# A change to a kernel

A Trainium2 kernel in raw Bass. Each change is traced through the code before it is run; then its result is given, and at the end why.

## The inputs

From the reference program:

~~~python
D_MODEL = 1024
BATCH = 1
SEQ = 512
DEPTH = 2
CHUNK = 64
Q_BLOCK = 128
N_A_LAYERS = DEPTH // 2
N_B_LAYERS = DEPTH - N_A_LAYERS
RWKV_HEAD = 64
RWKV_HEADS = D_MODEL // RWKV_HEAD
DECAY_LORA = 64
ICLR_LORA = 64
GATE_LORA = 160
LNX_EPS = 64e-5
MLA_HEADS = 16
QK_NOPE = 64
QK_ROPE = 32
V_HEAD = 64
Q_LORA = 384
KV_LORA = 256
ROPE_THETA = 10000.0
NEG_INF = -1e30
D_FF = 2816
CONV_W = 3
NORM_EPS = 1e-6
DEPTH_2 = 1
POOL_WIDTH = 512
POOL_WINDOWS = (2, 4, 8, 16)
N_POOL_GROUPS = len(POOL_WINDOWS)
POOL_GROUP = POOL_WIDTH // N_POOL_GROUPS
N_Q_HEADS = 8
N_KV_HEADS = 2
HEAD_DIM = 64
Q_GROUP = N_Q_HEADS // N_KV_HEADS
Q_WIDTH = N_Q_HEADS * HEAD_DIM
KV_WIDTH = N_KV_HEADS * HEAD_DIM
WINDOW = 128
BLOCK = 128
N_BRANCHES = 2
IN_WIDTH = POOL_WIDTH + Q_WIDTH + 2 * KV_WIDTH + N_BRANCHES * D_MODEL
D_FF_2 = ((8 * D_MODEL + 3 * 256 - 1) // (3 * 256)) * 256
EPS = 1e-6
_drawn_inputs = setup_inputs
def setup_inputs(seed=0):
    out = dict(first_inputs(seed))
    for name, value in second_inputs(seed + 1).items():
        if name != "x":
            out[name + "_2"] = value
    return out
def setup_inputs(seed=0):
    import zlib
    import numpy as np
    out = dict(_drawn_inputs(seed))
    spreads = {}
    factors = {'ffn_conv_b': 6.281,
     'a_w1': 8.0,
     'a_w2': 8.0,
     'norm_mix_2': 4.552,
     'pool_scale_2': 5.578,
     'sink_2': 64.0,
     'norm_ffn_2': 2.993}
    for name, (base, spread) in spreads.items():
        noise = np.random.default_rng([zlib.crc32(name.encode()), seed]).standard_normal(out[name].shape)
        drawn = base * np.exp(spread * noise) if base else spread * noise
        out[name] = __import__('jax').numpy.asarray(drawn.astype(out[name].dtype))
    for name, factor in factors.items():
        out[name] = (out[name] * factor).astype(out[name].dtype)
    return out
~~~

## The kernel

This version passes the check below. Parts that the changes do not touch are left out, as marked.

~~~python
from contextlib import ExitStack
import numpy as np
import concourse.bass as bass
from concourse import mybir
F32 = mybir.dt.float32
F32R = mybir.dt.float32r
ALU = mybir.AluOpType
ACT = mybir.ActivationFunctionType
AX = mybir.AxisListType
P = 128
T = 512
D = 1024
DT = D // P
TT = T // P
HEAD = 64
# ... lines 16 to 32 left out
PAD = 8
# ... lines 34 to 36 left out
    at, out = 0, {}
# ... lines 38 to 67 left out
def phase_list():
# ... lines 69 to 73 left out
    ffn("f0")
    out += [("kvd", 3, (8,) * 4), ("qd", 3, (8,) * 4), ("vt", 2, (8,) * 4), ("heads", 3 * PAIRS, (3,) * 4),
            ("o_w", 8, (8,) * 4)]
    ffn("f1")
    out += [("in", 10, (8,) * 4), ("gpool", 8, (8,) * 4), ("bpool", 8, (4,) * 4), ("attn", 16, (8, 4, 8, 4)),
            ("out", 8, (8,) * 4)]
    ffn("f2")
    return out
PHASES = phase_list()
ORDER = [p[0] for p in PHASES]
UNITS = {p[0]: p[1] for p in PHASES}
KS = {p[0]: p[2] for p in PHASES}
BY_SLOT = ("attn",)
STRAIGHT = ("r", "kl", "w_o", "in", "vt", "heads", "gpool", "bpool")
FENCES = ("kl",)
FLAT = [(name, u) for name in ORDER for u in range(UNITS[name])]
# ... lines 90 to 97 left out
START = starts()
FOLLOWS = dict(zip(ORDER, ORDER[1:] + ["end"]))
NORM_AT = {}
_first = 0
for _i, (_name, _n) in enumerate([("n_mix", 8), ("n_wo", 8), ("n_f0", 8), ("n_f0out", 8), ("n_mla", 8), ("n_ckv", 2),
                                  ("n_cq", 3), ("n_ow", 8), ("n_f1", 8), ("n_f1out", 8), ("n_in", 8), ("n_f2", 8),
# ... lines 104 to 110 stand in the diff
    SQ_USED_AT[_name] = _first
    _first += 0 if _name in SUMMED else _n - 1
NORMED_AT, _first = {}, 0
# ... lines 114 to 120 stand in the diff
    _first += 0 if _name in LATE_NORM else _n
RESID_AT = {"w_o": 0, "f0": 8, "o_w": 16, "f1": 24}
HIDDEN_AT = {"f0": 0, "f1": FT, "f2": 2 * FT}
MIXES = {"r": (0, 0, "b"), "k": (1, 1, "a"), "w1": (2, 3, "b"), "a1": (3, 4, "b"), "g1": (4, 5, "b")}
# ... lines 125 to 134 left out
def fill2_step(v, last=False):
    at = [f for f, (w, _) in enumerate(FILL2) if w == v][-1 if last else 0]
    return next(g for g in range(STEPS2) if fill2_before(g + 1) > at)
def unit2(v):
    name, u = UNITS2[v]
    return u % SLOTS, START[name][u % SLOTS] + u // SLOTS
def head_unit(u):
    return u % SLOTS, START["heads"][u % SLOTS] + u // SLOTS
WIDE = 3
FIRST_AHEAD = ((), (4,), (), (5,))
def over_units(eng, name, body, ahead=None, peel=0, wide=False):
    n, first = UNITS[name], START[name]
    def one(i, r):
        if ahead is not None and wide and isinstance(i, int) and i == 0:
            for u in FIRST_AHEAD[r]:
                ahead_of(ahead, FLAT.index((name, u)))
        elif ahead is not None:
            v = r + LEAD
            ahead(name, i + v // SLOTS, v % SLOTS, first[v % SLOTS] + i + v // SLOTS)
        body(i, r, first[r] + i)
    main = 0 if name in STRAIGHT else max(n - (LEAD if ahead is not None else 0), 0) // SLOTS
    for i in range(peel):
        for r in range(SLOTS):
            one(i, r)
    if main > 1:
        with eng.Fori(peel, main) as i:
            for r in range(SLOTS):
                one(i, r)
    elif main == 1:
        for r in range(SLOTS):
            one(0, r)
    for u in range(SLOTS * main, n):
        if ahead is not None and wide and u < SLOTS:
            for later in FIRST_AHEAD[u]:
                ahead_of(ahead, FLAT.index((name, later)))
        elif ahead is not None:
            g = FLAT.index((name, u)) + LEAD
            if g < len(FLAT) and (FLAT[g][0] == name or name not in FENCES):
                ahead_of(ahead, g)
        body(u // SLOTS, u % SLOTS, first[u % SLOTS] + u // SLOTS)
def ahead_of(ahead, g):
    name, u = FLAT[g]
    ahead(name, u // SLOTS, u % SLOTS, START[name][u % SLOTS] + u // SLOTS)
# ... lines 178 to 180 left out
def build(nc, dram, out_d):
    with ExitStack() as ctx:
# ... lines 183 to 187 left out
        def at(name, shape, offset, dt=F32):
            return nc.alloc_sbuf_tensor_at(name, list(shape), dt, offset=offset)
        ROW = T * 4
        X0, M0, A0, B0, R0, W0 = (place(n) for n in (8 * ROW, 8 * ROW + 32, 16 * ROW, 16 * ROW, 16 * ROW, 24 * ROW))
        x = at("x", [P, DT, T], X0)
        m = at("m", [P, DT, T], M0)
        opnd = {n: (at(f"{n}_hi", [P, DT, T], o, F32R), at(f"{n}_lo", [P, DT, T], o + 8 * ROW, F32R))
# ... lines 195 to 208 left out
        RSTD0 = place(ROW)
        rstd = at("rstd", [P, T], RSTD0)
        G0 = place(ROW + 32)
        G1 = place(ROW)
# ... lines 213 to 253 left out
        assert kept_rows["free"].pop(0) + ROW == kept_rows["free"].pop(0)
# ... lines 255 to 259 left out
        decay = at("decay", [P, NCH, CHUNK + 1], G0)
        lora2 = at("lora2", [P, 3, P], G1)
        tvec = at("tvec", [P, len(TILE_VECS) + 1], place(32))
        down_kv, down_q = at("down_kv", [P, 2, T], M0), at("down_q", [P, 3, T], A0)
        cq = (at("cq_hi", [P, 3, T], R0, F32R), at("cq_lo", [P, 3, T], R0 + 3 * ROW, F32R))
        ckv = (at("ckv_hi", [P, 2, T], R0 + 6 * ROW, F32R), at("ckv_lo", [P, 2, T], R0 + 8 * ROW, F32R))
        kf = [[at(f"kf{e}{p}", [P, T], R0 + (10 + 2 * e + p) * ROW) for p in range(2)] for e in range(2)]
        qf = [[at(f"qf{e}{p}", [P, T], (R0, B0)[e] + (14 + p) * ROW) for p in range(2)] for e in range(2)]
        v_all = [at(f"v_all{n}", [P, TT, T], M0 + 4 * n * ROW) for n in range(2)]
        prob = [at(f"prob{i}", [P, T], B0 + i * ROW) for i in range(4)]
        prob_t = [at(f"prob_t{p}", [P, TT, P], B0 + (4 + p) * ROW) for p in range(2)]
        o_tok = at("o_tok", [P, 8, HEAD], B0 + 6 * ROW)
        stat = at("stat", [P, 64], place(256))
        ends = at("ends", [P, NCH, 1], place(32))
        ZW = T + 2 * PAD
        R1 = R0 + 6 * ROW + 4 * ZW * 4
        q2, k2, v2 = at("q2", [P, 4, T], R0), at("k2", [P, T], R0 + 4 * ROW), at("v2", [P, T], R0 + 5 * ROW)
        z2 = at("z2", [P, 4, ZW], R0 + 6 * ROW)
        pool_w = at("pool_w", [P, 4, P], R1)
        win = [at(f"win{i}", [P, ZW], R1 + ROW + ZW * 4 * i) for i in range(2)]
        S2 = R1 + ROW + 2 * ZW * 4
        assert S2 + 3 * 1536 <= R0 + 16 * ROW
        s2 = [at(f"s2{i}", [P, 3 * P], o) for i, o in enumerate((S2, S2 + 1536, S2 + 3072, SQ0))]
        p2t = [at(f"p2t{p}", [P, 3, P], o) for p, o in enumerate((SQ0 + ROW, STD0))]
        v2n, o2_tok, dev2 = at("v2n", [P, TT, P], RSTD0), at("o2_tok", [P, 8, HEAD], G0), at("dev2", [P, T], G1)
        yp = (at("yp_hi", [P, 4, T], B0, F32R), at("yp_lo", [P, 4, T], B0 + 4 * ROW, F32R))
        ya = (at("ya_hi", [P, 4, T], B0 + 8 * ROW, F32R), at("ya_lo", [P, 4, T], B0 + 12 * ROW, F32R))
        gates = [at(f"gates{i}", [P, T], (G0, G1)[i]) for i in range(2)]
        assert cursor[0] <= 229344, cursor[0]
        bank = [ctx.enter_context(nc.psum_tensor(f"bank{b}", [P, T], F32)) for b in range(8)]
        def signals(text):
            return [ctx.enter_context(nc.semaphore(n)) for n in text.split()]
        w_loaded, w_high, w_split, unit_done, bank_free = (
            [ctx.enter_context(nc.semaphore(f"{n}{s}")) for s in range(SLOTS)]
            for n in ("w_loaded", "w_high", "w_split", "unit_done", "bank_free"))
# ... lines 295 to 322 left out
        (pool_loaded, pool_win, pool_dev, pool_done, pool_tmp, pool_high, pool_low, v2_done, v2_ready, s2_done,
         s2_biased, max2, bias2_ready, exp2_done, sink2_done, o2_step, p2t_done, p2t_ready, o2_done, ot2_done,
         ya_high, ya_low, gate_ready, mix_b, merged_tmp, merged_high) = signals(
# ... lines 326 to 337 left out
        def kl_evacuated(eng, u):
            eng.wait_ge(bank_free[u % SLOTS], START["kl"][u % SLOTS] + u // SLOTS + 1)
        def fixed_wait(eng):
            eng.wait_ge(const_loaded, 32)
        def wait_evacuated(eng, name):
            for s in range(SLOTS):
                eng.wait_ge(bank_free[s], START[FOLLOWS[name]][s])
        def read_down(act, name, dst, r):
            act.wait_ge(unit_done[r], START[name][r] + 1)
            act.activation(dst[:, r, :], bank[r][:, :], ACT.Copy).then_inc(bank_free[r], 1)
# ... lines 348 to 365 left out
        def _(sp):
# ... lines 367 to 398 left out
            for r in range(2):
                sp.wait_ge(unit_done[r], START["kl"][r] + 3)
# ... lines 401 to 423 left out
            wait_evacuated(sp, "f1dn2")
# ... lines 425 to 434 left out
        def _(pool):
            for j in range(DT):
                for lv in range(1, LEVELS + 1):
                    for p in range(2):
                        if lv == 1:
                            pool.wait_ge(masked, j * 8 + (SCORES.index((p, 0)) + 1))
# ... lines 441 to 452 left out
            for n, name in enumerate(SUMMED):
                i, first, _ = NORM_AT[name]
                for j in range(1, ON_POOL):
# ... lines 456 to 458 left out
                    elif n:
                        pool.wait_ge(sum_ready, NORM_AT[SUMMED[n - 1]][0] + 1)
# ... lines 461 to 464 left out
        def _(act):
            def high(name, i, r, c):
                n = tiles_of(name, i, r)
                act.wait_ge(w_loaded[r], (c + 1) * 16)
                act.wait_ge(unit_done[r], c)
                act.activation(w_hi[r][:, 0:n, :], raw[r][:, 0:n, :], ACT.Copy).then_inc(w_high[r], 1)
            def square(name, source, j):
                i, first, n = NORM_AT[name]
                if j >= 2 and name in SUMMED:
                    act.wait_ge(pool_summed, SUMMED.index(name) * (ON_POOL - 1) + max(j - 2, 1))
# ... lines 475 to 484 left out
            def norm(name, source, ready):
                for j in range(NORM_AT[name][2]):
                    ready(j)
                    square(name, source, j)
                root_mean(name)
# ... lines 490 to 493 left out
            def late_norm(name, tag, ready):
                for j in range(DT):
                    ready(j)
                    gained(tag, j)
                    square(name, lambda j: x[:, j, :], j)
                root_mean(name)
            def square_units(phase, name, source, read=None, tag=None, then=None):
                def body(i, r, c):
                    if read is not None:
                        act.wait_ge(unit_done[r], c + 1)
                        read(i, r).then_inc(bank_free[r], 1)
                    act.wait_ge(bank_free[r], c + 1)
                    square(name, source, SLOTS * i + r)
                    if tag is not None:
                        gained(tag, SLOTS * i + r)
                over_units(act, phase, body, high)
                if then is not None:
                    ahead_of(high, FLAT.index((then, 0)) + 2)
                root_mean(name)
                if then is not None:
                    ahead_of(high, FLAT.index((then, 0)) + 3)
            def normed(name, dst):
                first, n = NORMED_AT[name]
                for j in range(n):
                    act.wait_ge(normed_tmp, SCALED_AT[name] + j + 1)
                    act.activation(dst[0][:, j, :], tmp[j % 2][:, :], ACT.Copy).then_inc(normed_high, 1)
            def x_updated(name):
                return lambda j: act.wait_ge(x_ready, RESID_AT[name] + j + 1)
            def mix_base_of(phase, j, par):
                act.activation(sq[par][:, :], tile(hp, j, 1, T + 1), ACT.Copy,
                               scale=column(omu, MIXES[phase][1] * DT, j)).then_inc(mix_base, 1)
            def mix_high_of(phase, j, par):
                q, _, dst = MIXES[phase]
                act.wait_ge(mix_tmp, j + (q * DT + 1))
                act.activation(tile(opnd[dst][0], j), tmp[par][:, :], ACT.Copy).then_inc(mix_high, 1)
# ... lines 529 to 540 left out
            def read_out(name, write, mix=None):
                def body(i, r, c):
                    act.wait_ge(unit_done[r], c + 1)
# ... lines 544 to 550 left out
            norm("n_mix", lambda j: x[:, j, :], lambda j: act.wait_ge(x_loaded, 16 * DT))
# ... lines 552 to 565 left out
            def read_kl(i, r, c):
                u = SLOTS * i + r
                act.wait_ge(unit_done[r], c + 1)
                if KL[u] == "k":
                    n = KL[:u].count("k")
                    act.activation(k_t[:, n, :], bank[r][:, :], ACT.Copy).then_inc(bank_free[r], 1)
                else:
                    rows, dst, kind = {3: (slice(0, 64), lora_wa, ACT.Tanh), 7: (slice(64, P), lora_wa, ACT.Copy),
                                       10: (slice(0, P), lora_g0, ACT.Sigmoid),
                                       11: (slice(0, G_REST), lora_g1, ACT.Sigmoid)}[u]
                    act.activation(dst[rows, :], bank[r][rows, :], kind).then_inc(bank_free[r], 1)
# ... lines 577 to 586 left out
            def prep_inputs(q):
                act.wait_ge(lora_loaded, q * 32 + 32)
                act.activation(k_sq[:, :], tile(k_t, q), ACT.Square, scale=tv("k_k")).then_inc(ksq_ready, 1)
            def v_copy(q):
                act.wait_ge(v_done, q + 1)
                act.activation(v_s[:, :], bank[V_BANK][:, :], ACT.Copy).then_inc(vs_ready, 1)
# ... lines 593 to 595 left out
            def prep_decay_sigmoid(q):
                act.wait_ge(lora_done, q * 3 + 1)
                act.activation(sig_w[:, :], bank[lora_bank(q)][:, :], ACT.Sigmoid, bias=tv("w0")).then_inc(sigw_ready, 1)
            def prep_rate_sigmoid(q):
                act.wait_ge(lora_done, q * 3 + 2)
                act.activation(a_gate[:, :], bank[rate_bank(q)][:, :], ACT.Sigmoid, bias=tv("a0")).then_inc(agate_ready, 1)
            def prep_decay(q, first=False):
# ... lines 603 to 606 left out
                act.activation(decay[:, :, 1:CHUNK + 1], c3, ACT.Exp, scale=-DECAY_C).then_inc(decay_ready, 1)
                act.activation(inv_decay[:, :], cum[:, :], ACT.Exp, scale=DECAY_C).then_inc(invdec_ready, 1)
                act.wait_ge(lora_done, q * 3 + 3)
                act.activation(tile(z_t, q), bank[lora_bank(q)][:, :], ACT.Copy).then_inc(ggate_ready, 1)
            def natural_copy(q, n):
                b, dst = ((0, a_nat), (1, b_nat), (2, k_nat), (3, v_nat))[n]
# ... lines 613 to 615 left out
            def unit_diagonals(q):
                if q:
                    act.wait_ge(wu_done, q * 2)
                for p in range(2):
                    act.activation(inv_t[p][:, :, :], const("ident_half").unsqueeze(1).broadcast_to([P, TT, HEAD]),
                                   ACT.Copy).then_inc(near_ready, 1)
# ... lines 622 to 636 left out
            def split_high(j):
                act.wait_ge(scored, DT * 8)
                act.wait_ge(tile_done, j + 1)
                act.activation(opnd["a"][0][:, j, :], z_t[:, j, :], ACT.Copy).then_inc(z_high, 1)
            def core(j, ahead=True):
                for lv in range(1, LEVELS + 1):
                    for p in range(2):
                        act.wait_ge(z_done, j * 2 * LEVELS + (2 * (lv - 1) + p + 1))
                        act.activation(prod[p][:, :, :], bank[4 - 4 * p][:, 0:TT * HEAD].rearrange("p (c n) -> p c n", c=TT),
                                       ACT.Copy).then_inc(prod_ready, 1)
# ... lines 647 to 696 left out
            for u in range(UNITS["w_o"]):
# ... lines 698 to 702 left out
                act.wait_ge(unit_done[r], c + 1)
                act.activation(m[:, u, :], bank[WO_BANK[u]][:, :], ACT.Copy).then_inc(bank_free[r], 1)
# ... lines 705 to 709 left out
            def ffn(tag):
                for p, kt in enumerate(PARTS):
                    hidden = HIDDEN_AT[tag] + sum(PARTS[:p])
                    def gate_up(i, r, c):
                        h = 2 * i + (hidden + r // 2)
                        if r % 2 == 0:
# ... lines 716 to 719 left out
                            else:
# ... lines 721 to 723 left out
                                act.activation(gconv[:, :], gpad[:, 2:T + 2], ACT.Identity,
                                               scale=column(vecs, base + 2, 4 * ft), bias=column(vecs, base + 3, 4 * ft))\
# ... lines 726 to 734 left out
                    wide = tag != "f2" and p == 0
# ... lines 736 to 747 left out
            norm("n_ckv", lambda j: down_kv[:, j, :], lambda j: act.wait_ge(bank_free[j], START["kvd"][j] + 1))
            normed("ckv", ckv)
            over_units(act, "qd", lambda i, r, c: read_down(act, "qd", down_q, r), high)
            norm("n_cq", lambda j: down_q[:, j, :], lambda j: act.wait_ge(bank_free[j], START["qd"][j] + 1))
            def read_v(n):
                for e, c in enumerate(V_ORDER):
                    act.wait_ge(*((vt_done, n * (TT - 1) + e + 1) if e < TT - 1 else (unit_done[n], START["vt"][n] + 1)))
# ... lines 755 to 764 left out
            def keys(i):
                r, c = head_unit(3 * i)
                act.wait_ge(unit_done[r], c + 1)
                if i >= 2:
                    act.wait_ge(s_done, 8 * (i - 1))
                act.activation(kf[i % 2][0][0:NOPE, :], bank[i % 2][0:NOPE, :], ACT.Copy).then_inc(k_ready, 1)
                act.activation(kf[i % 2][1][0:NOPE, :], bank[i % 2][NOPE:P, :], ACT.Copy).then_inc(bank_free[r], 1)
            def queries(i):
                r, c = head_unit(3 * i + 1)
                act.wait_ge(unit_done[r], c + 1)
                if i >= 2:
                    act.wait_ge(s_done, 8 * (i - 1))
                act.activation(qf[i % 2][0][0:NOPE, :], bank[1 - i % 2][0:NOPE, :], ACT.Copy).then_inc(q_nope, 1)
                act.activation(qf[i % 2][1][0:NOPE, :], bank[1 - i % 2][NOPE:P, :], ACT.Copy).then_inc(bank_free[r], 1)
            def exp(g):
                t, n = g % 8, score_width(g % 8)
                act.wait_ge(bias_ready, g + 1)
                act.activation(prob[g % 4][:, 0:n], bank[4 + g % 2][:, 0:n], ACT.Exp, scale=MLA_SCALE,
                               bias=stat[:, 8 + t:9 + t], accum_out=sums_of(g // 8)[:, t:t + 1]).then_inc(exp_done, 1)
            def turned_copy(g):
                n = g % 8 // 2 + 1
                act.wait_ge(pt_done, g + 1)
                act.activation(prob_t[g % 2][:, 0:n, :], bank[6 + g % 2][:, 0:n * P].rearrange("p (c n) -> p c n", c=n),
                               ACT.Copy).then_inc(pt_ready, 1)
            def output_high(i):
                act.wait_ge(ot_done, i + 1)
                act.activation(opnd["a"][0][:, i, :], bank[3][:, :], ACT.Copy).then_inc(o_high, 1)
# ... lines 792 to 798 left out
            for g in range(8 * PAIRS):
# ... lines 800 to 804 left out
                elif t == 1 and i + 1 < PAIRS:
# ... lines 806 to 809 left out
                elif t == 3:
                    if i:
                        output_high(i - 1)
                    head_high(3 * i + 8)
                elif t == 5:
                    head_high(3 * i + 9)
            output_high(PAIRS - 1)
            square_units("o_w", "n_ow", lambda j: m[:, j, :],
# ... lines 818 to 826 stand in the diff
                act.activation(tmp[0][:, :], bank[4 + 2 * (g % 2)][:, :], ACT.Copy, scale=vec("pool_scale", g))\
                    .then_inc(pool_tmp, 1)
                act.wait_ge(pool_tmp, g + 1)
                act.activation(yp[0][:, g, :], tmp[0][:, :], ACT.Copy).then_inc(pool_high, 1)
            def read_in(i, r, c):
                u = SLOTS * i + r
                if u >= 6:
                    pool_copy(u - 6)
                if u == 9:
# ... lines 836 to 849 stand in the diff
                act.activation(s2[g % 4][:, 0:w], s2[g % 4][:, 0:w], ACT.Exp, bias=negmax2(g // 8)[:, t:t + 1],
                               accum_out=sums2(g // 8)[:, t:t + 1]).then_inc(exp2_done, 1)
            def turned_copy2(g):
                w = width2(g % 8)
                act.wait_ge(p2t_done, g + 1)
                act.activation(p2t[g % 2][:, 0:w, :], bank[4 + g % 2][:, 0:w * P].rearrange("p (c n) -> p c n", c=w),
                               ACT.Copy).then_inc(p2t_ready, 1)
            def sink_exps(j):
                act.wait_ge(o2_step, 4 * j + 1)
                act.activation(sink_exp, sink_exp, ACT.Exp).then_inc(sink2_done, 1)
            def output2_high(j):
                act.wait_ge(ot2_done, j + 1)
                act.activation(ya[0][:, j, :], bank[7][:, :], ACT.Copy).then_inc(ya_high, 1)
            def gate_logits(v):
                r, c = unit2(v)
                act.wait_ge(unit_done[r], c + 1)
                act.activation(m[:, v, :], bank[v % 2][:, :], ACT.Copy).then_inc(bank_free[r], 1)
            def gate_sigmoids(n):
                r, c = unit2(4 * n + 3)
                act.wait_ge(bank_free[r], c + 1)
                act.activation(m[:, 4 * n:4 * n + 4, :], m[:, 4 * n:4 * n + 4, :], ACT.Sigmoid).then_inc(gate_ready, 1)
            exp2(0)
            exp2(1)
            for g in range(STEPS2):
                j, t = g // 8, g % 8
                turned_copy2(g)
                if g + 2 < STEPS2:
                    exp2(g + 2)
                if t == 6:
                    sink_exps(j)
                if t == 3 and j:
                    output2_high(j - 1)
                for v in range(len(UNITS2)):
                    if fill2_step(v) == g:
                        ahead_of(high, FLAT.index(("gpool", 0)) + v + LEAD)
                    if v < 8 and fill2_step(v, True) + 1 == g:
                        gate_logits(v)
                        if v % 4 == 3:
                            gate_sigmoids(v // 4)
            output2_high(3)
            def gate_attn(i, r, c):
                n = 2 * i + r // 2
                if r % 2 == 0:
                    act.wait_ge(unit_done[r], c + 1)
                    act.wait_ge(bank_free[r + 1], i + START["attn"][r + 1])
                    act.activation(gates[r // 2][:, :], bank[r][:, :], ACT.Sigmoid).then_inc(bank_free[r], 1)
                else:
                    act.wait_ge(merged_tmp, n + 1)
                    act.activation(tile(opnd["c"][0], n), tmp[r // 2][:, :], ACT.Copy).then_inc(merged_high, 1)
            over_units(act, "attn", gate_attn, high)
            square_units("out", "n_f2", lambda j: x[:, j, :], tag="f2")
            ffn("f2")
            square_units("f2dn2", "n_final", lambda j: x[:, j, :])
        @block.vector
        def _(dve):
            def low(name, i, r, c):
                n = tiles_of(name, i, r)
                dve.wait_ge(w_high[r], c + 1)
                dve.wait_ge(unit_done[r], c)
                dve.tensor_tensor(w_lo[r][:, 0:n, :], raw[r][:, 0:n, :], w_hi[r][:, 0:n, :].bitcast(F32),
                                  ALU.subtract).then_inc(w_split[r], 1)
            def root(name):
                i = NORM_AT[name][0]
                dve.wait_ge(std_ready, i + 1)
                dve.reciprocal(rstd[:, :], std[:, :]).then_inc(rstd_ready, 1)
                dve.wait_ge(rstd_ready, i + 1)
            def gained_low(name, j):
                vecs_at, first = LATE_NORM[name]
                dve.wait_ge(normed_high, NORMED_AT[name][0] + j + 1)
                dve.scalar_tensor_tensor(opnd["a"][1][:, j, :], x[:, j, :], vec(vecs_at, first + j),
                                         opnd["a"][0][:, j, :].bitcast(F32), ALU.mult, ALU.subtract)\
                    .then_inc(normed_low, 1)
            def residual(name, gain, tag=None):
                for j in range(DT):
                    k = RESID_AT[name] + j
                    dve.scalar_tensor_tensor(tmp[j % 2][:, :], m[:, j, :], vec(gain[0], gain[1] + j), rstd[:, :],
                                             ALU.mult, ALU.mult).then_inc(resid_tmp, 1)
                    dve.wait_ge(resid_tmp, k + 1)
                    dve.tensor_tensor(x[:, j, :], x[:, j, :], tmp[j % 2][:, :], ALU.add).then_inc(x_ready, 1)
                    if tag and j:
                        gained_low(tag, j - 1)
                if tag:
                    gained_low(tag, DT - 1)
            def normed(name, src, gain, dst):
                first, n = NORMED_AT[name]
                def scale(j):
                    dve.scalar_tensor_tensor(tmp[j % 2][:, :], src(j), vec(gain[0], gain[1] + j), rstd[:, :],
                                             ALU.mult, ALU.mult).then_inc(normed_tmp, 1)
                if first:
                    dve.wait_ge(normed_low, first)
                scale(0)
                for j in range(n):
                    if j + 1 < n:
                        if j >= 1:
                            dve.wait_ge(normed_low, first + j)
                        scale(j + 1)
                    dve.wait_ge(normed_high, first + j + 1)
                    dve.tensor_tensor(dst[1][:, j, :], tmp[j % 2][:, :], dst[0][:, j, :].bitcast(F32),
                                      ALU.subtract).then_inc(normed_low, 1)
# ... lines 949 to 953 left out
            def mix_low_of(phase, j, par):
                q, _, dst = MIXES[phase]
# ... lines 956 to 989 left out
                dve.scalar_tensor_tensor(hp[:, j, 1:T + 1], x[:, j, :], vec("norm_g", j), rstd[:, :],
                                         ALU.mult, ALU.mult).then_inc(h_ready, 1)
# ... lines 992 to 1079 left out
            def masks(q):
# ... lines 1081 to 1084 left out
                for i, (p, n) in enumerate(SCORES):
                    dst, mask = ((ab, "strict"), (rb, "incl"), (ak, "strict"), (rk, "incl"))[n]
                    dve.wait_ge(scored, q * 8 + (i + 1))
                    dve.tensor_tensor(dst[p][:, :, :], halves_of(score_bank(p, n)), each(mask), ALU.mult).then_inc(masked, 1)
# ... lines 1089 to 1233 left out
            def ffn(tag):
                for p, kt in enumerate(PARTS):
                    hidden = HIDDEN_AT[tag] + sum(PARTS[:p])
                    def gate_up(i, r, c):
                        h = 2 * i + (hidden + r // 2)
                        if r % 2 == 0:
                            dve.wait_ge(unit_done[r], c + 1)
# ... lines 1241 to 1257 left out
                        else:
                            dve.wait_ge(gate_act, h + 1)
                            dve.tensor_tensor(gact[0][:, :], gact[0][:, :], rstd[:, :], ALU.mult).then_inc(act_scaled, 1)
                            dve.wait_ge(unit_done[r], c + 1)
# ... lines 1262 to 1269 left out
                    def read_down_proj(i, r, c):
                        t = SLOTS * i + r
                        dst = tile(x if tag == "f2" else m, t)
                        dve.wait_ge(unit_done[r], c + 1)
                        if p == 0 and tag != "f2":
                            dve.tensor_copy(dst, bank[r][:, :]).then_inc(bank_free[r], 1)
# ... lines 1276 to 1278 left out
                    wide = tag != "f2" and p == 0
# ... lines 1280 to 1284 left out
            def x_tile(j):
# ... lines 1286 to 1300 left out
            def kvd(i, r, c):
                if r != 2:
                    return
                dve.wait_ge(unit_done[r], c + 1)
# ... lines 1305 to 1331 left out
            def rope_terms(i):
                r, c = head_unit(3 * i + 2)
                dve.wait_ge(unit_done[r], c + 1)
# ... lines 1335 to 1351 left out
            def output_low(i):
                dve.wait_ge(o_high, i + 1)
                dve.tensor_tensor(opnd["a"][1][:, i, :], bank[3][:, :], opnd["a"][0][:, i, :].bitcast(F32),
# ... lines 1355 to 1364 left out
            for g in range(8 * PAIRS):
# ... lines 1366 to 1370 left out
                elif t == 2:
                    head_low(3 * i + 7)
                elif t == 3:
# ... lines 1374 to 1376 left out
                elif t == 4 and i + 1 < PAIRS:
                    rope_terms(i + 1)
                elif t == 5:
# ... lines 1380 to 1384 left out
            over_units(dve, "o_w", lambda i, r, c: None, low)
            ahead_of(low, FLAT.index(("f1gu0", 0)) + 2)
            root("n_ow")
            residual("o_w", ("norm_g", 40), "f1")
            ahead_of(low, FLAT.index(("f1gu0", 0)) + 3)
            root("n_f1")
# ... lines 1391 to 1400 stand in the diff
            def stepped(ins):
                ins.then_inc(pool_win, 1)
                pool_steps[0] += 1
            def pool_deviation(g):
                w = POOL_W[g]
                dve.wait_ge(bank_free[g], START["in"][g] + 1)
                dve.wait_ge(zeroed, 5)
                src, length, k = z2[:, g, :], ZW, 1
                while k < w:
                    dst = win[pool_steps[0] % 2]
                    stepped(dve.tensor_tensor(dst[:, 0:length - k], src[:, 0:length - k], src[:, k:length], ALU.add))
                    dve.wait_ge(pool_win, pool_steps[0])
                    src, length, k = dst, length - k, 2 * k
                o = PAD - w // 2
                if g:
                    dve.wait_ge(pool_done, g)
                stepped(dve.tensor_scalar(dev2[:, :], src[:, o:o + T], 1.0 / w, None, ALU.mult))
                dve.wait_ge(pool_win, pool_steps[0])
                for e, lo in enumerate((0, T - PAD)):
                    a = (2 * g + e) * PAD
                    stepped(dve.tensor_tensor(dev2[:, lo:lo + PAD], src[:, o + lo:o + lo + PAD],
                                              const("inv_count", lo=a, hi=a + PAD), ALU.mult))
                dve.wait_ge(pool_win, pool_steps[0])
# ... lines 1424 to 1434 stand in the diff
                w, off0 = (hi - lo) * P, (lo - t // 2 + 1) * P
                buf = s2[g % 4]
                if g >= 4:
                    dve.wait_ge(p2t_done, g - 3)
# ... lines 1439 to 1452 left out
            def output2_scaled(j):
# ... lines 1454 to 1459 left out
                dve.wait_ge(o2_done, j + 1)
                dve.tensor_tensor(o2_tok[:, :, :], bank[6][:, :].rearrange("p (t n) -> p t n", t=8),
                                  inv2.unsqueeze(2).broadcast_to([P, 8, HEAD]), ALU.mult).then_inc(o2_step, 1)
            def output2_low(j):
                dve.wait_ge(ya_high, j + 1)
                dve.tensor_tensor(ya[1][:, j, :], bank[7][:, :], ya[0][:, j, :].bitcast(F32), ALU.subtract)\
                    .then_inc(ya_low, 1)
            def gated_pool(v):
                r, c = unit2(v)
                dve.wait_ge(unit_done[r], c + 1)
                dve.wait_ge(gate_ready, (v - 8) // 4 + 1)
                dve.tensor_tensor(m[:, v - 8, :], m[:, v - 8, :], bank[v % 2][:, :], ALU.mult).then_inc(bank_free[r], 1)
            for g in range(3):
                biased(g)
            for g in range(STEPS2):
# ... lines 1475 to 1479 left out
                if t == 1 and j:
                    output2_scaled(j - 1)
                if t == 3 and j:
                    output2_low(j - 1)
                for v in range(len(UNITS2)):
                    if fill2_step(v) == g:
                        ahead_of(low, FLAT.index(("gpool", 0)) + v + LEAD)
                    if v >= 8 and fill2_step(v, True) + 1 == g:
                        gated_pool(v)
            output2_scaled(3)
            output2_low(3)
            def merge(i, r, c):
                if r % 2 == 0:
                    return
                n, gate = 2 * i + r // 2, gates[r // 2]
                dve.wait_ge(unit_done[r], c + 1)
                dve.wait_ge(bank_free[r - 1], i + (START["attn"][r - 1] + 1))
                dve.tensor_tensor(tmp[r // 2][:, :], gate[:, :], bank[r][:, :], ALU.mult).then_inc(bank_free[r], 1)
                dve.wait_ge(bank_free[r], c + 1)
                dve.tensor_tensor(tmp[r // 2][:, :], tmp[r // 2][:, :], tile(m, n), ALU.add).then_inc(merged_tmp, 1)
                dve.wait_ge(merged_high, n + 1)
                dve.tensor_tensor(tile(opnd["c"][1], n), tmp[r // 2][:, :], tile(opnd["c"][0], n).bitcast(F32),
                                  ALU.subtract).then_inc(mix_b, 1)
            over_units(dve, "attn", merge, low)
            def add_out(i, r, c):
                t = SLOTS * i + r
                dve.wait_ge(unit_done[r], c + 1)
                dve.tensor_tensor(tile(x, t), tile(x, t), bank[r][:, :], ALU.add).then_inc(bank_free[r], 1)
            over_units(dve, "out", add_out, low)
            for j in range(DT):
                gained_low("f2", j)
            root("n_f2")
            wait_evacuated(dve, "out")
            ffn("f2")
            root("n_final")
            for j in range(DT):
                dve.scalar_tensor_tensor(x[:, j, :], x[:, j, :], vec("norm_final", j), rstd[:, :],
                                         ALU.mult, ALU.mult).then_inc(out_ready, 1)
        @block.tensor
        def _(pe):
            def dense(name, operand, ready=None, then=None, norm_of=None, wide=None, inside=None):
                def body(i, r, c):
                    hi, lo = operand(r)
                    kt = KS[name][r]
                    if wide is not None and isinstance(i, int) and SLOTS * i + r < WIDE:
                        if r == 0:
                            wide_start(name, (hi, lo), ready, wide)
                        return
                    pe.wait_ge(w_split[r], c + 1)
                    pe.wait_ge(bank_free[r], c)
                    for k in range(kt):
                        if inside is not None and isinstance(i, int) and i == 0:
                            inside(r, k)
                        if ready is not None and r == 0:
                            ready(r, k)
                        for n, (w, a) in enumerate(((w_hi, hi), (w_lo, hi), (w_hi, lo))):
                            mm = pe.matmul(bank[r][:, :], w[r][:, k, :], a[:, k, :],
                                           start=(k == 0 and n == 0), stop=(k == kt - 1 and n == 2))
                    mm.then_inc(unit_done[r], 1)
                    if then is not None:
                        then(i, r)
                    if norm_of is not None and SLOTS * i + r:
                        sum_squares(norm_of, SLOTS * i + r - 1)
                if norm_of is None:
                    over_units(pe, name, body, peel=int(name not in STRAIGHT and (wide is not None or inside is not None)))
                else:
                    for u in range(UNITS[name]):
                        body(u // SLOTS, u % SLOTS, START[name][u % SLOTS] + u // SLOTS)
                    sum_squares(norm_of, UNITS[name] - 1)
            def wide_start(name, operand, ready, norm):
                hi, lo = operand
                for u in range(WIDE):
                    pe.wait_ge(w_split[u], START[name][u] + 1)
                    pe.wait_ge(bank_free[u], START[name][u])
                for k in range(DT):
# ... lines 1555 to 1558 left out
                    for u in range(WIDE):
# ... lines 1560 to 1562 left out
                        if k == DT - 1:
                            mm.then_inc(unit_done[u], 1)
                sum_squares(norm, DT - 1)
            def sum_squares(name, j):
# ... lines 1567 to 1572 left out
                if name in SUMMED and j == j0:
                    pe.wait_ge(pool_summed, (SUMMED.index(name) + 1) * (ON_POOL - 1))
# ... lines 1575 to 1582 left out
            def norm(name):
                for j in range(NORM_AT[name][2]):
                    sum_squares(name, j)
            def normed(name):
                return lambda r, k: pe.wait_ge(normed_low, NORMED_AT[name][0] + k + 1)
# ... lines 1588 to 1590 left out
            dense("r", lambda r: opnd["b"], lambda r, k: pe.wait_ge(mix_low, q * DT + k + 1))
            def kl_unit(u):
# ... lines 1593 to 1609 left out
                mm.then_inc(unit_done[r], 1)
            HP = [slice(0, HEAD), slice(HEAD, P)]
# ... lines 1612 to 1638 left out
            def w_o_steps(u, steps):
                r, c = u % SLOTS, START["w_o"][u % SLOTS] + u // SLOTS
                hi, lo = opnd["a"]
                for k in steps:
                    if k == 0:
# ... lines 1644 to 1646 left out
                        elif u == 7:
                            pe.wait_ge(bank_free[0], START["w_o"][0] + 1)
# ... lines 1649 to 1652 left out
                if k == DT - 1:
                    mm.then_inc(unit_done[r], 1)
# ... lines 1655 to 1663 left out
            def front(q, last=None):
# ... lines 1665 to 1679 left out
                for pair in SCORE_PAIRS:
                    for p, n in pair:
# ... lines 1682 to 1685 left out
                        if (p, n) == (0, 2):
                            pe.wait_ge(masked, q * 8 + (SCORES.index((0, 1)) + 1))
# ... lines 1688 to 1704 left out
            def core(j, ahead=True):
                q = j + 1
                for lv in range(1, LEVELS + 1):
# ... lines 1708 to 1717 left out
                    for p in range(2):
                        b = 4 - 4 * p
                        pe.wait_ge(prod_ready, j * 2 * LEVELS + (2 * (lv - 1) + p + 1))
                        if lv == 1:
                            pe.wait_ge(masked, j * 8 + (SCORES.index((p, 2)) + 1))
# ... lines 1723 to 1765 left out
                for c in range(TT):
                    for h in range(2):
                        for p in range(2):
                            dst = bank[1 - h][HP[p], :].rearrange("p (two c n) -> p two c n", two=2, c=TT)
# ... lines 1770 to 1852 left out
            def ffn(tag):
                for p, kt in enumerate(PARTS):
                    hidden = HIDDEN_AT[tag] + sum(PARTS[:p])
                    dense(f"{tag}gu{p}", lambda r: opnd["a"], normed(tag),
                          wide={"f0": "n_f0", "f1": "n_f1"}.get(tag) if p == 0 else None)
                    def hidden_low(r, k):
                        s = 1 + 2 * (k % 2)
                        pe.wait_ge(bank_free[s], START[f"{tag}gu{p}"][s] + k // 2 + 1)
# ... lines 1861 to 1867 left out
            def values(n):
# ... lines 1869 to 1871 left out
                for e, tok in enumerate(V_ORDER):
# ... lines 1873 to 1875 left out
                    elif tok < 3:
                        pe.wait_ge(bank_free[tok], START["vt"][tok])
# ... lines 1878 to 1882 left out
                    mm.then_inc(vt_done if e < TT - 1 else unit_done[r], 1)
# ... lines 1884 to 1887 left out
            def fill(step):
# ... lines 1889 to 1903 left out
                if k == HEAD_TILES[u % 3] - 1:
                    mm.then_inc(unit_done[r], 1)
# ... lines 1906 to 1947 left out
            pe.wait_ge(bank_free[1], START["vt"][1] + 1)
# ... lines 1949 to 1963 left out
                    weighted(g - 1)
                if t == 2 and i:
                    turn_output(i - 1)
            weighted(8 * PAIRS - 1)
# ... lines 1968 to 1974 stand in the diff
                    pe.wait_ge(bank_free[1], START["in"][1] + 2)
                    for c in range(TT):
                        mm = pe.transpose(bank[5][:, cols(c)], v2[:, cols(c)], const("ident"))
                    mm.then_inc(v2_done, 1)
                if 5 <= u < 9:
                    g = u - 5
                    if g == 0:
                        pe.wait_ge(pool_loaded, 16)
                    pe.wait_ge(pool_dev, g + 1)
                    if g >= 2:
# ... lines 1985 to 1991 stand in the diff
                    r, c = unit2(v)
                    hi, lo = opnd["a"] if v < 8 else yp
                    if k == 0:
                        if v == 8:
                            pe.wait_ge(pool_low, 4)
                        pe.wait_ge(w_split[r], c + 1)
                        if v >= 2:
                            before, n = unit2(v - 2)
# ... lines 2000 to 2003 left out
                    if k == KS[name][0] - 1:
                        mm.then_inc(unit_done[r], 1)
            def scores2(g):
# ... lines 2007 to 2010 left out
                pe.matmul(bank[2 + g % 2][:, 0:(hi - lo) * P], q2[HP[p], j, cols(t // 2)], k2[HP[p], lo * P:hi * P],
# ... lines 2012 to 2061 left out
            dense("out", lambda r: opnd["c"], lambda r, k: pe.wait_ge(mix_b, k + 1), norm_of="n_f2")
# ... lines 2063 to 2110 left out
def lay_out(v):
# ... lines 2112 to 2116 left out
        per_tile(v["norm_g"]), per_tile(v["a_mu"][0]), per_tile(v["kv_norm_g"]), per_tile(v["kv_a_norm_g"]),
# ... lines 2118 to 2165 left out
    attn = v["w_attn_branch_2"][0].reshape(8, HEAD, D)[order].reshape(512, D)
    out["gpool"], out["bpool"] = units_of(w[:, 1280:2304]), units_of(v["w_pool_branch_2"][0])
    gate, branch = units_of(w[:, 2304:]), units_of(attn)
# ... lines 2169 to 2184 left out
~~~

## The check

Each version is built for the chip and then run in the instruction-level simulator with its race detector on. The run must end, and the outputs must be finite and agree with the reference within bounds. A version can fail by a data race, a semaphore race, a deadlock, NaN or inf, wrong values, a read of memory that it has not written, or a refusal by the build. The simulator fills memory that was never written with NaN and refuses most reads of bytes that still belong to an earlier tile. The race detector takes semaphore waits and drains, with what follows from them, as order. Queue order serves between TensorE's matmuls and transposes, except in the row-tile case below; on another engine it does not order a compute instruction's write after an earlier compute instruction's read, whatever the distance. It also counts as data races, when nothing orders them, two engines on one PSUM bank and 32-partition quadrant, reads included; two matmuls from different row tiles of one tiling mode into one bank and quadrant; and two Pool instructions in which different Q7 cores both read or both write the same 16 partitions, the cores being counted from each operand's start partition. A wait on an engine's compute instruction covers its earlier compute instructions. Most reads of SBUF or PSUM bytes last written under another tensor's name are refused, padding included.

## Change 1, to the kernel above

~~~diff
--- before.py
+++ after.py
@@ -104,7 +104,7 @@
                                   ("n_final", 8)]):
     NORM_AT[_name] = (_i, _first, _n)
     _first += _n
-SUMMED = ("n_wo", "n_f0", "n_f0out", "n_ow", "n_f1", "n_f1out", "n_f2", "n_final")
+SUMMED = ("n_wo", "n_f0", "n_f0out", "n_ow", "n_f1", "n_f1out", "n_in", "n_f2", "n_final")
 ON_POOL = 6
 SQ_USED_AT, _first = {}, 0
 for _name, (_, _, _n) in NORM_AT.items():
@@ -114,7 +114,7 @@
 for _name, _n in (("f0", 8), ("kv", 8), ("q", 8), ("ckv", 2), ("cq", 3), ("f1", 8), ("in", 8), ("f2", 8)):
     NORMED_AT[_name] = (_first, _n)
     _first += _n
-LATE_NORM = {"f0": ("norm_g", 16), "f1": ("norm_g", 48), "f2": ("norm_ffn", 0)}
+LATE_NORM = {"f0": ("norm_g", 16), "f1": ("norm_g", 48), "in": ("norm_mix", 0), "f2": ("norm_ffn", 0)}
 SCALED_AT, _first = {}, 0
 for _name, (_, _n) in NORMED_AT.items():
     SCALED_AT[_name] = _first
@@ -818,9 +818,8 @@
                          lambda i, r: act.activation(tile(m, SLOTS * i + r), bank[r][:, :], ACT.Copy), then="f1gu0")
             late_norm("n_f1", "f1", x_updated("o_w"))
             ffn("f1")
-            square_units("f1dn2", "n_f1out", lambda j: m[:, j, :])
-            norm("n_in", lambda j: x[:, j, :], x_updated("f1"))
-            normed("in", opnd["a"])
+            square_units("f1dn2", "n_f1out", lambda j: m[:, j, :], then="in")
+            late_norm("n_in", "in", x_updated("f1"))
             def pool_copy(g):
                 act.wait_ge(pool_done, g + 1)
                 act.wait_ge(pool_low, g)
@@ -836,14 +835,7 @@
                     act.wait_ge(v2_done, 1)
                     act.activation(v2n[:, :, :], bank[5][:, :].rearrange("p (c n) -> p c n", c=TT), ACT.Copy)\
                         .then_inc(v2_ready, 1)
-                act.wait_ge(unit_done[r], c + 1)
-                if u < 4:
-                    act.activation(z2[:, u, PAD:PAD + T], bank[r][:, :], ACT.Copy).then_inc(bank_free[r], 1)
-                elif u < 6:
-                    act.activation((k2, v2)[u - 4][:, :], bank[r][:, :], ACT.Copy).then_inc(bank_free[r], 1)
-                else:
-                    act.activation(q2[:, u - 6, :], bank[r][:, :], ACT.Copy, scale=HEAD ** -0.5).then_inc(bank_free[r], 1)
-            over_units(act, "in", read_in, high)
+            over_units(act, "in", read_in, high, wide=True)
             def exp2(g):
                 t, w = g % 8, width2(g % 8) * P
                 act.wait_ge(bias2_ready, g + 1)
@@ -1391,10 +1383,11 @@
             dve.memset(gpad[:, 0:2], 0.0).then_inc(zeroed, 1)
             dve.wait_ge(zeroed, 3)
             ffn("f1")
+            ahead_of(low, FLAT.index(("in", 0)) + 2)
             root("n_f1out")
-            residual("f1", ("norm_g", 56))
+            residual("f1", ("norm_g", 56), "in")
+            ahead_of(low, FLAT.index(("in", 0)) + 3)
             root("n_in")
-            normed("in", x_tile, ("norm_mix", 0), opnd["a"])
             dve.memset(z2[:, :, 0:PAD], 0.0).then_inc(zeroed, 1)
             dve.memset(z2[:, :, PAD + T:ZW], 0.0).then_inc(zeroed, 1)
             pool_steps = [0]
@@ -1424,11 +1417,18 @@
                 dve.tensor_tensor(dev2[:, :], dev2[:, :], z2[:, g, PAD:PAD + T], ALU.subtract).then_inc(pool_dev, 1)
             def pooling(i, r, c):
                 u = SLOTS * i + r
+                dve.wait_ge(unit_done[r], c + 1)
+                if u < 6:
+                    dst = z2[:, u, PAD:PAD + T] if u < 4 else (k2, v2)[u - 4][:, :]
+                    dve.tensor_tensor(dst, bank[r][:, :], rstd[:, :], ALU.mult).then_inc(bank_free[r], 1)
+                else:
+                    dve.scalar_tensor_tensor(q2[:, u - 6, :], bank[r][:, :], HEAD ** -0.5, rstd[:, :], ALU.mult,
+                                             ALU.mult).then_inc(bank_free[r], 1)
                 if u >= 6:
                     pool_split(dve, u - 6)
                 if 4 <= u < 8:
                     pool_deviation(u - 4)
-            over_units(dve, "in", pooling, low)
+            over_units(dve, "in", pooling, low, wide=True)
             def biased(g):
                 j, t = g // 8, g % 8
                 (lo, hi), p = BLOCKS2[t // 2], t % 2
@@ -1968,7 +1968,6 @@
             turn_output(PAIRS - 1)
             dense("o_w", lambda r: opnd["a"], lambda r, k: pe.wait_ge(o_low, k + 1), norm_of="n_ow")
             ffn("f1")
-            norm("n_in")
             def beside_in(i, r):
                 u = SLOTS * i + r
                 if u == 7:
@@ -1985,7 +1984,7 @@
                         pe.wait_ge(pool_tmp, g - 1)
                     pe.matmul(bank[4 + 2 * (g % 2)][:, :], pool_w[:, g, :], dev2[:, :], start=True, stop=True)\
                         .then_inc(pool_done, 1)
-            dense("in", lambda r: opnd["a"], normed("in"), beside_in)
+            dense("in", lambda r: opnd["a"], normed("in"), beside_in, wide="n_in")
             def fill2(g):
                 for v, k in FILL2[fill2_before(g):fill2_before(g + 1)]:
                     name, u = UNITS2[v]
~~~

### Trace

1. The diff, hunk by hunk.
 - `SUMMED` gains "n_in": its squares are now partly summed on Pool (`pool_summed`, `sum_ready`).
 - `LATE_NORM` gains "in" with ("norm_mix", 0); `SCALED_AT` offsets after it shift.
 - ScalarE: `square_units("f1dn2", …, then="in")` and `late_norm("n_in", …)` replace `norm` and `normed`.
 - ScalarE `read_in` loses its evacuations; it keeps `pool_copy` and the `v2n` copy; `wide=True`.
 - VectorE: `ahead_of(low, …)` for "in" units 2 and 3, `residual(…, "in")`, no `normed("in")`.
 - VectorE `pooling` evacuates every bank of "in", multiplying by `rstd`, into `z2`, `k2`, `v2`, `q2`.
 - TensorE: `norm("n_in")` goes and `dense("in", …, wide="n_in")` comes.

2. Weight order. Taking LEAD as 2 (its line is left out), `f1dn2` units 6 and 7 prefetch "in" 0 and 1. The two explicit `ahead_of` calls give 2 and 3, `FIRST_AHEAD` gives 4 at u=1 and 5 at u=3, and u=4 goes on with 6. VectorE and ScalarE both run 2, 3, 4, 5, 6, so each unit is split once, in one order, on both engines.

3. Wide start on TensorE. "in" is in `STRAIGHT`, so `main` and `peel` are 0 and `i` is always an int. At u=0 `wide_start` does units 0 to 2 and signals `unit_done[0..2]`; u=1 and 2 return. `beside_in` is skipped for u<3, where its printed actions (u=7, and 5 to 8) do nothing. No signal is lost.

4. Operand "a". `gained("in", j)` writes `opnd["a"][0]` after `x_updated`, and `gained_low` subtracts after `normed_high`. ScalarE has by then seen every `unit_done` of `f1dn2`, which follows the `f1gu` matmuls that read "a" on the same queue; the page on the tensor engine in the Trainium skill says matmuls start and complete in program order. TensorE waits on `normed_low` for each k. The body of `gained` is left out, but "f1" takes the same route through it.

5. Does moving the evacuation to VectorE close a cycle? At u=5 VectorE runs `pool_deviation(1)`, which waits for `pool_done` 1. TensorE gives that in `beside_in` at u=5 after `pool_dev` 1, which VectorE made at u=4. At u=7 it waits for `pool_done` 3, from TensorE at u=7. That needs `pool_dev` 3 (VectorE, u=6) and `pool_tmp` 1 (ScalarE `pool_copy(0)`). TensorE unit 8 needs bank 0 free of unit 4, evacuated earlier. No cycle appears.

6. Legality of the new operands. `tensor_tensor(dst, bank[r], rstd)` has one PSUM input and one SBUF input; the PSUM page allows at most one tensor input from PSUM. The scalar form for `q2` is the same with an immediate. The outputs are fp32 in SBUF, which closes it.

7. Consumers of `z2`, `k2`, `v2`. `pool_deviation(g)` waits `bank_free[g]` at `START["in"][g] + 1`, now signalled by the VectorE write of `z2[:, g]`. The `v2` transpose waits `bank_free[1]` at +2, the signal of unit 5. Each count still names the right write.

8. Lifetime of `rstd`. `root("n_in")` writes it after the last `residual` multiply, which a `resid_tmp` wait has covered. It used to have its last use in `normed("in")`, before the phase's matmuls could finish. It is now read by VectorE for each of units 0 to 9. Who else uses those bytes? The allocation says `rstd = at("rstd", [P, T], RSTD0)` and `v2n … = at("v2n", [P, TT, P], RSTD0)`. Both hold 512 fp32, 2048 bytes, at the same offset, so they overlap completely.

9. Writer of `v2n`: ScalarE, in `read_in` at u=9: `pool_copy(3)`, then `act.wait_ge(v2_done, 1)`, then the `activation(v2n…)`. The removed block carried `act.wait_ge(unit_done[r], c + 1)`, but that stood after the `v2n` copy in the body. What does ScalarE know when it writes `v2n`?
 - `v2_done` 1: TensorE at u=7, after VectorE's unit 5.
 - `pool_done` 4: TensorE at u=8, after `pool_dev` 4, VectorE's u=7. Unit 7's read of `rstd` is covered.
 - `pool_low` 3: by its name and its place, `pool_split(dve, 2)` at u=8, which follows the evacuation of unit 8; its body is left out. Taken so, unit 8's read is covered.
 - Unit 9: nothing. VectorE reads `rstd` for `q2[:, 3, :]` only after `unit_done[1]` for unit 9, and ScalarE never waits for that evacuation before writing `v2n`.

10. Could the order run the other way, with VectorE's unit 9 read waiting for ScalarE's write? VectorE at u=9 first runs `low` for the unit two ahead, which waits on `w_high`. ScalarE issues that `high` in its `ahead` step at u=9, before the body with the `v2n` copy, so it does not cover the copy. Then comes `unit_done`, from TensorE, whose unit 9 waits only for `w_split` of 9, the bank and `normed_low`. Nothing leads through `v2_ready`. The two accesses are unordered.

11. Which comes first in time? In its body at u=9, after `pool_done` 4, ScalarE has two 512-wide activations and then the `v2n` copy. TensorE has 24 matmuls of 512 columns for unit 9, about 5 µs at the skill's 216 ns each, but ScalarE's `high` for `gpool` 1, in its `ahead` step at u=9, already waits for them by `unit_done[1]`. So the order in time is open; if the `v2n` write lands before VectorE reads `rstd`, that read then takes `v2` data in place of the reciprocal root. That read would also be one of bytes last written under another name.

12. Remaining place: `z2` edges. The two memsets signal `zeroed`, awaited at 5 before pooling, and they touch columns disjoint from the evacuations.

13. Forecast: the fault is the unordered pair ScalarE write of `v2n` and VectorE read of `rstd` for unit 9, at the same 2048 bytes. It holds on every schedule as a data race. The same read may instead be refused as holding another tensor's bytes, which ranks second; wrong values would be the result without either check.

Verdict before the run: it fails with a data race (chance of passing: 4 in 100).

### Result

The version failed with a data race.

~~~text
RaceCondition: Single-core race (core 0)
WRITE(v2n_181) without proper synchronization with prior op READ(rstd_78) which is DVE instruction #1549, but this WRITE is only synchronized with DVE instructions through #1547.
Prior Instruction I-8635 : DVE TensorScalarPtr wait:S[unit_done1]>=55 out=[dt.float32@q2_168_set+1536:[[2048, 128], [1, 512]]] in=[dt.float32@bank1_set:[[512, 128], [1, 512]], 0.125, dt.float32@rstd_78_set:[[512, 128], [1, 512]]] op0=AluOpType.mult reverse0=False op1=AluOpType.mult reverse1=False apply_transpose=False is_tensor_scalar_addr=False is_scalar_tensor_tensor=True is_tensor_tensor_scan=False negate_second_output=False  update:S[bank_free1]++1
Current Instruction I-4285 : ACT Activation wait:S[v2_done]>=1 out=[dt.float32@v2n_181_set:[[512, 128], [1, 512]]] in=[dt.float32@bank5_set:[[512, 128], [1, 512]], 0, 1, 0] func=ActivationFunctionType.Copy  update:S[v2_ready]++1
~~~

## Trying a fix

Steps 8 to 10 found this pair: prior DVE #1549 reads rstd_78 into q2_168 for unit 9; current ACT I-4285 writes v2n_181, synchronized only through #1547. Before the copy, ScalarE needs the prior instruction's bank_free1 increment: count c + 1, here 55.

~~~diff
--- before.py
+++ after.py
@@ -833,4 +833,5 @@
                     pool_copy(u - 6)
                 if u == 9:
+                    act.wait_ge(bank_free[r], c + 1)
                     act.wait_ge(v2_done, 1)
                     act.activation(v2n[:, :, :], bank[5][:, :].rearrange("p (c n) -> p c n", c=TT), ACT.Copy)\
~~~

The new wait counts VectorE's unit 9 evacuation, after which rstd has no reader left in this phase. It closes no cycle: ScalarE's high step and pool_copy(3) both stand before it, and TensorE's unit 9 needs neither v2_ready nor the copy. Later bank_free[1] increments come after gate_logits or gate_ready, so after this wait. The main risk is a later fault in left-out attention lines that relied on ScalarE's former evacuations. Chance of passing: 84 in 100.

The patched version gave wrong values.

~~~text
output 0 (1, 512, 1024): relative error 1.304e-01 (under 2e-2 is asked for); farthest at (0, 140, 732): 0.32187575101852417 for 1.0460940599441528
~~~

### A second try, on top of the first

The run shows the race on rstd_78 gone and a fault that it hid: output 0 has relative error 1.304e-01 against 2e-2. Change 1's late_norm leaves opnd["a"] as x times norm_mix, and only pooling multiplies by rstd. But fill2 reads opnd["a"] for v below 8, and the even attn units likely do too. Their logits reach gate_logits and gate_attn unscaled, so both sigmoids are wrong. The repair must scale them. ScalarE's scale is one value per partition, whereas rstd varies along the row, so VectorE multiplies. rstd must then outlive v2n, which moves onto v2: both are 2048 bytes, and v2 is dead at v2_done. pool_dev stands at 4 after pooling, so attn gate n is count n + 5. The first wait stays, now harmless.

~~~diff
--- before.py
+++ after.py
@@ -282,5 +282,5 @@
         s2 = [at(f"s2{i}", [P, 3 * P], o) for i, o in enumerate((S2, S2 + 1536, S2 + 3072, SQ0))]
         p2t = [at(f"p2t{p}", [P, 3, P], o) for p, o in enumerate((SQ0 + ROW, STD0))]
-        v2n, o2_tok, dev2 = at("v2n", [P, TT, P], RSTD0), at("o2_tok", [P, 8, HEAD], G0), at("dev2", [P, T], G1)
+        v2n, o2_tok, dev2 = at("v2n", [P, TT, P], R0 + 5 * ROW), at("o2_tok", [P, 8, HEAD], G0), at("dev2", [P, T], G1)
         yp = (at("yp_hi", [P, 4, T], B0, F32R), at("yp_lo", [P, 4, T], B0 + 4 * ROW, F32R))
         ya = (at("ya_hi", [P, 4, T], B0 + 8 * ROW, F32R), at("ya_lo", [P, 4, T], B0 + 12 * ROW, F32R))
@@ -854,8 +854,4 @@
                 act.wait_ge(ot2_done, j + 1)
                 act.activation(ya[0][:, j, :], bank[7][:, :], ACT.Copy).then_inc(ya_high, 1)
-            def gate_logits(v):
-                r, c = unit2(v)
-                act.wait_ge(unit_done[r], c + 1)
-                act.activation(m[:, v, :], bank[v % 2][:, :], ACT.Copy).then_inc(bank_free[r], 1)
             def gate_sigmoids(n):
                 r, c = unit2(4 * n + 3)
@@ -876,15 +872,12 @@
                     if fill2_step(v) == g:
                         ahead_of(high, FLAT.index(("gpool", 0)) + v + LEAD)
-                    if v < 8 and fill2_step(v, True) + 1 == g:
-                        gate_logits(v)
-                        if v % 4 == 3:
-                            gate_sigmoids(v // 4)
+                    if v < 8 and v % 4 == 3 and fill2_step(v, True) + 2 == g:
+                        gate_sigmoids(v // 4)
             output2_high(3)
             def gate_attn(i, r, c):
                 n = 2 * i + r // 2
                 if r % 2 == 0:
-                    act.wait_ge(unit_done[r], c + 1)
-                    act.wait_ge(bank_free[r + 1], i + START["attn"][r + 1])
-                    act.activation(gates[r // 2][:, :], bank[r][:, :], ACT.Sigmoid).then_inc(bank_free[r], 1)
+                    act.wait_ge(pool_dev, n + 5)
+                    act.activation(gates[r // 2][:, :], gates[r // 2][:, :], ACT.Sigmoid).then_inc(bank_free[r], 1)
                 else:
                     act.wait_ge(merged_tmp, n + 1)
@@ -1466,4 +1459,8 @@
                 dve.tensor_tensor(ya[1][:, j, :], bank[7][:, :], ya[0][:, j, :].bitcast(F32), ALU.subtract)\
                     .then_inc(ya_low, 1)
+            def gate_logits(v):
+                r, c = unit2(v)
+                dve.wait_ge(unit_done[r], c + 1)
+                dve.tensor_tensor(m[:, v, :], bank[v % 2][:, :], rstd[:, :], ALU.mult).then_inc(bank_free[r], 1)
             def gated_pool(v):
                 r, c = unit2(v)
@@ -1486,13 +1483,14 @@
                     if fill2_step(v) == g:
                         ahead_of(low, FLAT.index(("gpool", 0)) + v + LEAD)
-                    if v >= 8 and fill2_step(v, True) + 1 == g:
-                        gated_pool(v)
+                    if fill2_step(v, True) + 1 == g:
+                        (gated_pool if v >= 8 else gate_logits)(v)
             output2_scaled(3)
             output2_low(3)
             def merge(i, r, c):
-                if r % 2 == 0:
-                    return
                 n, gate = 2 * i + r // 2, gates[r // 2]
                 dve.wait_ge(unit_done[r], c + 1)
+                if r % 2 == 0:
+                    dve.tensor_tensor(gate[:, :], bank[r][:, :], rstd[:, :], ALU.mult).then_inc(pool_dev, 1)
+                    return
                 dve.wait_ge(bank_free[r - 1], i + (START["attn"][r - 1] + 1))
                 dve.tensor_tensor(tmp[r // 2][:, :], gate[:, :], bank[r][:, :], ALU.mult).then_inc(bank_free[r], 1)
~~~

Every printed gate logit is now scaled before its sigmoid, and rstd stays intact until root("n_f2"). No space is added. VectorE scales gate n only after its merge of the previous user, and ScalarE's sigmoid follows by pool_dev. The pool sigmoids run one step later, so ScalarE waits on an earlier VectorE step. The risks are a left-out use of pool_dev or of v2's bytes, a left-out order that rested on ScalarE's reads, or a cycle through the left-out steps. Chance of passing: 78 in 100.

The patched version passed the check.

The pass bears out both causes together, on the simulator only; the patched version was not run on a chip. It cures the fault. That the even `attn` units read `opnd["a"]` was a guess at left-out lines, and no run tested a hunk of the second try alone. The first try's `bank_free` wait is more order than the moved `v2n` needs. Given up are `gate_logits` and `gate_attn`'s direct read of the bank on ScalarE, and one step before each pool sigmoid.

## Why change 1 failed

A buffer may be placed over another's bytes only if its first write is ordered after the last read of the old value. The code's own layout puts `v2n` at `RSTD0`. Before change 1, `rstd` was last read in `normed("in")`, the "in" matmuls waited for `normed_low`, and `v2_done` came after them.

The second rule is algebraic. `rstd` holds one factor per token, a column of every result of a matmul on `opnd["a"]`, so it may be applied after the matmul. A sigmoid is not linear, so the factor must be in before it. `normed("in")` had put it into the operand that all readers of `opnd["a"]` share. Afterwards each reader's result has to be scaled, and `rstd` has to live until the last of them.

A chip is at risk too. The Trainium skill's big-picture page calls engines independent and unsynchronised access to the same memory a real hazard, so in the failing version unit 9 could be scaled by `v2` data (not run).

The trace in hindsight. The forecast was right about the first failure, and by the right cause. Steps 8 to 10 decided it.

Step 12 is false in "Remaining place: `z2` edges". Other consumers of the unscaled `opnd["a"]` remained, among them the eight `gpool` units in `fill2`. The first try ended the race and the check then found wrong values; the patched version, which scales the gates, passed.

The refusal ranked second in step 13 was not what stopped the run. Step 9 guessed at the left-out `pool_split`, step 2 at LEAD, step 4 at `gained`. Step 10 is wrong in a detail: `dense` calls `ready` only for `r == 0`, so unit 9 (r = 1) does not itself wait for `normed_low`; the conclusion stands. Step 11's 216 ns is a bf16 figure, and its order in time is not borne out: the message names the read as the prior op and the write as the current one.

To carry over. When a scaling moves from before a matmul to its evacuation, the scale vector lives longer: check each buffer placed over its bytes against the last new read, and check that every consumer of the unscaled operand applies the scale.
